# A change to a kernel

A Trainium2 kernel in raw Bass. Each change is traced through the code before it is run; then its result is given, and at the end why.

## The inputs

From the reference program:

~~~python
D_MODEL = 1024
BATCH = 1
SEQ = 512
DEPTH = 2
NORM_EPS = 1e-6
ROPE_BASE = 10000.0
RW_HEADS = 4
RW_HEAD_DIM = 64
RW_DIM = RW_HEADS * RW_HEAD_DIM
RW_DECAY_RANK = 32
RW_A_RANK = 32
RW_V_RANK = 32
RW_GATE_RANK = 64
RW_GN_EPS = 64e-5
RW_IN = 3 * RW_DIM + RW_DECAY_RANK + RW_A_RANK + RW_GATE_RANK
RET_HEADS = 4
RET_HEAD_DIM = 64
RET_DIM = RET_HEADS * RET_HEAD_DIM
RET_CHUNK = 128
RET_IN = 4 * RET_DIM
MLA_HEADS = 8
MLA_NOPE = 64
MLA_ROPE = 32
MLA_V = 64
MLA_Q_RANK = 384
MLA_KV_RANK = 256
MLA_DIM = MLA_HEADS * MLA_V
MLA_IN = MLA_Q_RANK + MLA_KV_RANK + MLA_ROPE
ATTN_BLOCK = 128
IN_DIM = RW_IN + RET_IN + MLA_IN
MIX_DIM = RW_DIM + RET_DIM + MLA_DIM
D_FF = -(-(8 * D_MODEL) // (3 * 256)) * 256
N_EVEN = (DEPTH + 1) // 2
N_ODD = DEPTH // 2
RG_WIDTH = D_MODEL
RG_HEADS = 8
RG_HEAD_DIM = RG_WIDTH // RG_HEADS
RG_CONV = 4
RG_C = 8.0
RG_CONV_LEFT = 2
SC_WIDTH = D_MODEL
SC_CONV = 3
SC_CONV_LEFT = 1
EVEN_IN = 2 * RG_WIDTH + 4 * SC_WIDTH
GLA_HEADS = 4
def setup_inputs(seed=0):
    out = dict(first_inputs(seed))
    for name, value in second_inputs(seed + 1).items():
        if name != "x":
            out[name + "_2"] = value
    return out
def setup_inputs(seed=0):
    import zlib
    import numpy as np
    out = dict(_drawn_inputs(seed))
    spreads = {}
    factors = {'rw_gn_b': 3.125,
     'rw_v0': 28.192,
     'mla_q_norm': 3.71,
     'rg_gate_b_2': 8.0,
     'rw_v1': 6.404,
     'rw_v2': 6.641}
    for name, (base, spread) in spreads.items():
        noise = np.random.default_rng([zlib.crc32(name.encode()), seed]).standard_normal(out[name].shape)
        drawn = base * np.exp(spread * noise) if base else spread * noise
        out[name] = jnp.asarray(drawn.astype(out[name].dtype))
    for name, factor in factors.items():
        out[name] = (out[name] * factor).astype(out[name].dtype)
    return out
~~~

## The kernel

This version passes the check below. Parts that the changes do not touch are left out, as marked.

~~~python
from contextlib import ExitStack
import numpy as np
import concourse.bass as bass
from concourse import mybir
ALU = mybir.AluOpType
ACT = mybir.ActivationFunctionType
F32 = mybir.dt.float32
F32R = mybir.dt.float32r
I32 = mybir.dt.int32
AX_X = mybir.AxisListType.X
P = 128
D = 1024
T = 512
NT = T // P
DT = D // P
DEPTH = 2
EPS = 1e-6
RW_H, RW_HD = 4, 64
RW_DIM = RW_H * RW_HD
RW_HP = RW_DIM // P
RW_PA = 7
RW_GN_EPS = 64e-5
RW_CHUNK = 64
NC = T // RW_CHUNK
HALF_E = float(np.exp(-0.5))
RET_H = 4
MLA_H, MLA_NOPE, MLA_ROPE, MLA_V = 8, 64, 32, 64
MLA_QK = MLA_NOPE + MLA_ROPE
QT, KVT = 3, 2
Q_RANK, KV_RANK = QT * P, KVT * P
MLA_SCALE = MLA_QK ** -0.5
D_FF = 2816
FT = D_FF // P
FH = FT // 2
GLA_H, GLA_DV = 4, 256
GLA_CHUNK = 64
BANKS = 8
SLOTS = 2
SLOT = 2048
NEG = -3.0e38
LEVELS = (2, 4, 8, 16, 32)
GLA_PARTS = ((0, 2), (1, 3), (5,), (4, 6))
PAR = {}
def _par(name, n):
    PAR[name] = (sum(c for _, c in PAR.values()), n)
# ... lines 46 to 55 left out
NPAR = sum(c for _, c in PAR.values())
CON = {}
def _con(name, n):
    CON[name] = (sum(c for _, c in CON.values()), n)
# ... lines 60 to 63 left out
FIRST_CON = 3 * P + 2
# ... lines 65 to 72 left out
NCON = sum(c for _, c in CON.values())
def constants():
    c = np.zeros((P, NCON), np.float32)
    def put(name, a):
        o, n = CON[name]
        c[:, o:o + n] = a
# ... lines 79 to 156 left out
def is_split(name):
    return not name.startswith(("q_up", "kv_up"))
def pack_slabs(x):
    def cols(w, start, n):
        k = w.shape[0] // P
        return np.transpose(w[:, start:start + n].reshape(k, P, n), (1, 0, 2)).reshape(P, k * n)
    def padded(w, start, n, at):
        z = np.zeros((P, w.shape[0] // P, P), np.float32)
        z[:, :, at:at + n] = cols(w, start, n).reshape(P, -1, n)
        return z.reshape(P, -1)
    def tiles(w, *starts):
        return np.concatenate([cols(w, s, P) for s in starts], axis=1)
# ... lines 169 to 213 left out
def pack_gates(x):
    return np.ascontiguousarray(x["rg_gate_w_2"][0].reshape(4, DT, P, P).transpose(2, 1, 0, 3).reshape(P, DT, 4 * P))
def pack_params(x):
    a = np.zeros((P, NPAR), np.float32)
    def put(name, v):
        o, n = PAR[name]
        a[:, o:o + n] = v.reshape(n, P).T
# ... lines 221 to 242 left out
NSMALL = GLR + 2 * T
def pack_small(x):
    a = np.zeros((P, NSMALL), np.float32)
    for l in range(DEPTH):
        o = LORA + l * RW_DIM
        a[0:32, o:o + RW_DIM] = x["rw_w2"][l]
        a[32:64, o:o + RW_DIM] = x["rw_a2"][l]
        a[64:128, o:o + RW_DIM] = x["rw_g2"][l]
    a[:, V1:V1 + 64] = np.transpose(x["rw_v1"][0].reshape(2, P, 32), (1, 0, 2)).reshape(P, 64)
    a[0:32, V2:V2 + RW_DIM] = x["rw_v2"][0]
    for d in range(2):
        a[16 * d:16 * d + 16, GLR + d * T:GLR + (d + 1) * T] = x["gla_w_gate_lr_2"][0, d]
    return a
class Count:
    def __init__(self):
        self.given, self.seen = {}, {}
        self.sem, self.value = None, 0
    def up(self, sem):
        self.given[id(sem)] = self.given.get(id(sem), 0) + 1
        self.sem, self.value = sem, self.given[id(sem)]
        return sem
    def next(self, sem, n=1):
        self.seen[id(sem)] = self.seen.get(id(sem), 0) + n
        return self.seen[id(sem)]
def two_blocks(nc, x_in, pos_in, slabs_in, par_in, small_in, gates_in, con_in, out):
    with ExitStack() as ctx:
        def sb(name, shape, dt=F32):
            return ctx.enter_context(nc.sbuf_tensor(name, shape, dt))
        def sem(name):
            return ctx.enter_context(nc.semaphore(name))
# ... lines 273 to 296 left out
        banks = [ctx.enter_context(nc.psum_tensor(f"bank{i}", [P, T], F32)) for i in range(BANKS)]
        def A(t, n=1):
            return arena[:, t:t + n, :]
        def R(t):
            return arena_split[:, t, :]
        def flat(t, n):
            return arena[:, t:t + n, :].rearrange("p a b -> p (a b)")
        def cst(name):
            o, n = CON[name]
            return con[:, o:o + n]
        def pr(name, m=0):
            o, _ = PAR[name]
            return par[:, o + m:o + m + 1]
# ... lines 310 to 316 left out
        high_ready, parts_ready = sem("high_ready"), sem("parts_ready")
        slab_loaded = [sem(f"slab_loaded{i}") for i in range(SLOTS)]
        psum_ready, act_released, dve_released = sem("psum_ready"), sem("act_released"), sem("dve_released")
# ... lines 320 to 377 left out
        HN_HIGH, HN_LOW = 31, 39
        MIX_ORDER = (4, 5, 6, 7, 2, 3, 0, 1)
        MIX_HIGH = {4: 33, 5: 34, 6: 35, 7: 36, 2: 31, 3: 32, 0: 25, 1: 26}
        EVEN_ORDER = (8, 9, 10, 11, 12, 13, 14, 0, 1, 2, 3, 4, 5, 6, 15, 7)
        FF_HIGH, FF_LOW = list(range(10, 21)), list(range(21, 31)) + [4]
# ... lines 383 to 386 left out
        def rg_a(d):
            return A((30, 47)[d])[:, 0, :]
        def ring_tile(side, n):
            return side[:, n // 4, n % 4 * T:(n % 4 + 1) * T]
        def gla_t(hd, d, i):
            n = 3 * d + i
            return ring_tile(ring_high_plain, n) if hd % 3 == 2 else A((25, 47)[hd % 3] + n)[:, 0, :]
        def gv(j):
            return flat(8 + 2 * j, 2)
        def gla_state(hd, d, n):
            o = (d * 7 + n - 1) * 256
            if hd % 2:
                return flat(35, 7)[:, o:o + 256]
            return ring_low_plain[:, o // SLOT, o % SLOT:o % SLOT + 256]
        GLA_KT, GLA_PT, GLA_O, GLA_SQ, GLA_DEV = 31, 33, 42, 44, 46
        def gla_mix(m):
            return m // 2 + 4 * (m % 2)
        def finished(key):
            return book[key][0] + 1
        def bank(key):
            return banks[book[key][0] % BANKS]
        def taken(key):
            _, who, count = book[key]
            return released[who], count
        block = ctx.enter_context(nc.Block())
        @block.tensor
        def _(pe):
            cnt = Count()
            def group(key, owner):
                n = len(order)
                if n >= BANKS:
                    _, who, count = book[order[n - BANKS]]
                    pe.wait_ge(released[who], count)
                owned[owner].append(key)
                book[key] = (n, owner, len(owned[owner]))
                order.append(key)
                return banks[n % BANKS]
            def slab(name):
                n = slab_index[name]
                slot = n % SLOTS
                pe.wait_ge(slab_loaded[slot], 16 * (n // SLOTS + 1))
                slab_group[n] = len(order)
                return ring[:, slot, :]
            def split_slab(name):
                slab_group[slab_index[name]] = len(order)
                n = split_index[name]
                pe.wait_ge(slab_split, n + 1)
                return ring_high[:, n % SLOTS, :], ring_low[:, n % SLOTS, :]
            def product(out, weight, right, start, stop):
                pe.matmul(out, weight[0], right[0], start=start, stop=False)
                pe.matmul(out, weight[0], right[1], start=False, stop=False)
                return pe.matmul(out, weight[1], right[0], start=False, stop=stop)
            def split_gemm(key, owner, weights, rights, step=None):
                b = group(key, owner)
                for k, (w, r) in enumerate(zip(weights, rights)):
                    if step:
                        step(k)
                    mm = product(b[:, :], w, r, k == 0, k == len(weights) - 1)
                mm.then_inc(psum_ready, 1)
            def parts(highs, lows):
                return [(R(a), R(b)) for a, b in zip(highs, lows)]
            def split_tiles(pair_of_views, first, kt):
                high, low = pair_of_views
                return [(high[:, first + k * P:first + (k + 1) * P], low[:, first + k * P:first + (k + 1) * P])
                        for k in range(kt)]
            def gemm(key, owner, out_rows, weights, rights, step=None, N=T):
                b = group(key, owner)
                for k, (w, r) in enumerate(zip(weights, rights)):
                    if step:
                        step(k)
                    mm = pe.matmul(b[out_rows, 0:N], w, r, start=(k == 0), stop=(k == len(weights) - 1))
                mm.then_inc(psum_ready, 1)
            hn_parts = parts(range(HN_HIGH, HN_HIGH + DT), range(HN_LOW, HN_LOW + DT))
            rows = slice(0, P)
            def wtiles(view, first, kt, m=P):
                return [view[:, first + k * m:first + (k + 1) * m] for k in range(kt)]
            def pair(name, keys, owners, step=None):
                for n, (key, owner) in enumerate(zip(keys, owners)):
                    split_gemm(key, owner, split_tiles(split_slab(name), n * DT * P, DT), hn_parts,
                               step if n == 0 else None)
            def parts_step(k):
                pe.wait_ge(parts_ready, cnt.next(parts_ready))
            def token_major(out, name, j, start, stop):
                high, low = split_slab(name)
                js = slice(j * P, (j + 1) * P)
                for k in range(DT):
                    ks = slice(k * 256, (k + 1) * 256)
                    mm = product(out, tuple(x[:, js] for x in hn_parts[k]), (high[:, ks], low[:, ks]),
                                 start and k == 0, stop and k == DT - 1)
                return mm
            def norm_sum(tag):
                pe.wait_ge(squares_summed, cnt.next(squares_summed))
                gemm(("ss", tag), "act", rows, [cst("ones")], [A(51)[:, 0, :]])
            def latent_norms(l):
                pe.wait_ge(con_loaded, 16)
                pe.wait_ge(small_loaded, 16)
                pe.wait_ge(latent_squares_ready, cnt.next(latent_squares_ready))
                gemm(("mqs", l), "act", rows, [cst("ones")] * QT, [A(m)[:, 0, :] for m in range(QT)])
                gemm(("mkvs", l), "act", rows, [cst("ones")] * KVT, [A(QT + m)[:, 0, :] for m in range(KVT)])
                gemm(("krot", l), "dve", slice(64, 96), [cst("rot_mla")[64:96, :]], [A(30)[64:96, 0, :]])
            def retention_rope(l):
                for i in range(4):
                    pe.wait_ge(*taken(("rqk", l, i)))
                    gemm(("rrot", l, i), "dve", rows, [cst("rot_ret")], [A(17 + i)[:, 0, :]])
            def low_rank(l, n, r):
                w = small[:, LORA + l * RW_DIM:LORA + (l + 1) * RW_DIM]
                for hp in range(2):
                    gemm(("z", l, n, hp), "act", rows, [w[r, hp * P:(hp + 1) * P]], [A(16)[r, 0, :]])
            def decay_and_rate(l):
                pe.wait_ge(lora_ready, cnt.next(lora_ready))
                low_rank(l, 0, slice(0, 32))
                low_rank(l, 1, slice(32, 64))
# ... lines 499 to 604 left out
                def gram(key, owner, left, right, hp, e):
                    b = group(key, owner)
                    r = slice(64 * e, 64 * e + 64)
                    for j in range(NT):
                        mm = pe.matmul(b[:, j * P:(j + 1) * P], A(left + hp)[r, 0, j * P:(j + 1) * P],
                                       A(right + hp)[r, 0, j * P:(j + 1) * P], start=(j == 0), stop=(j == NT - 1))
                    mm.then_inc(psum_ready, 1)
                def tokm(t, j, hd):
                    return flat(t, 2)[:, j * RW_DIM + hd * 64:j * RW_DIM + (hd + 1) * 64]
# ... lines 614 to 678 left out
                def own_scores(n):
                    name, left, hp, e = own[n]
                    gram((name, l, hp, e), "dve", left, Rf, hp, e)
# ... lines 682 to 754 left out
                def out_weights(m):
                    return split_tiles(split_slab(f"out{l}_{m // 2}"), (m % 2) * DT * P, DT)
# ... lines 757 to 784 left out
            def rg_gates(m):
                if m < 2:
                    pe.wait_ge(first_gates_loaded, 16)
                else:
                    pe.wait_ge(gates_loaded, 16)
                pe.wait_ge(conv_ready, cnt.next(conv_ready))
                for n in range(4):
                    w = A(m)[:, 0, n * P:(n + 1) * P]
                    gemm(("gate_ri", m, n // 2, n % 2), "act", rows, [w], [A(19 + m % 2)[:, 0, :]])
            for m in range(DT):
# ... lines 795 to 797 left out
                pair(f"even_gb_zb{m}", [("gb", m), ("zb", m)], ["dve", "act"])
            mix = dict(zip(EVEN_ORDER, parts([HN_HIGH + k for k in EVEN_ORDER], EVEN_ORDER)))
            held = []
            for m in range(2):
                w = split_tiles(split_slab(f"even_out{m}"), 0, 2 * DT)
                bk = group(("eo", m), "act")
                held.append((bk, w))
                for k in EVEN_ORDER[:-2]:
                    if m == 0:
# ... lines 807 to 818 left out
            def square_step(m):
                pe.wait_ge(residual_square_ready, m + 1)
            gemm(("ss", "odd"), "act", rows, [cst("ones")] * DT, [A(m)[:, 0, :] for m in range(DT)], square_step)
            for n in range(4):
                pair(f"odd_qk{n}", [("qk", 2 * n), ("qk", 2 * n + 1)], ["act"] * 2, parts_step if n == 0 else None)
            split_gemm("lr", "act", split_tiles(split_slab("odd_lr"), 0, DT), hn_parts)
            def gla_gates(hd):
                pe.wait_ge(*taken("lr"))
                for d in range(2):
                    gemm(("gz", hd, d), "dve", rows, [small[0:32, GLR + d * T + hd * P:GLR + d * T + (hd + 1) * P]],
                         [A(24)[0:32, 0, :]])
            gla_gates(0)
            gla_gates(1)
            for n in range(4):
                for jj in range(2):
                    b = group(("gv", n, jj), "act")
                    for i in range(2):
                        mm = token_major(b[:, i * 256:(i + 1) * 256], f"odd_v{n}", 2 * jj + i, i == 0, i == 1)
                    slab_group[slab_index[f"odd_v{n}"]] = len(order) - 1
                    mm.then_inc(psum_ready, 1)
            for n in range(4):
                pair(f"odd_r{n}", [("gr", 2 * n), ("gr", 2 * n + 1)], ["act"] * 2)
            def gla_scores(hd):
                pe.wait_ge(gla_inputs_ready, cnt.next(gla_inputs_ready))
                for d in range(2):
                    b = group(("gs", hd, d), "dve")
                    for j in range(NT):
                        js = slice(j * P, (j + 1) * P)
                        mm = pe.matmul(b[:, js], gla_t(hd, d, 2)[:, js], gla_t(hd, d, 1)[:, js], start=(j == 0), stop=(j == NT - 1))
                    mm.then_inc(psum_ready, 1)
                for d in range(2):
                    b = group(("gkt", hd, d), "act")
                    for j in range(NT):
                        js = slice(j * P, (j + 1) * P)
                        mm = pe.transpose(b[:, js], gla_t(hd, d, 0)[:, js], cst("ident"))
                    mm.then_inc(psum_ready, 1)
                for steps in GLA_PARTS:
                    for d in range(2):
                        pe.wait_ge(*taken(("gkt", hd, d)))
                        b = group(("gkv", hd, d, steps), "dve")
                        for i, step in enumerate(steps):
                            c = step if d == 0 else NC - 1 - step
                            j, r = c // 2, slice(64 * (c % 2), 64 * (c % 2) + 64)
                            mm = pe.matmul(b[:, i * 256:(i + 1) * 256], A(GLA_KT + d)[r, 0, j * P:(j + 1) * P],
                                           gv(j)[r, hd * 256:(hd + 1) * 256], start=(i == 0),
                                           stop=(i == len(steps) - 1))
                        mm.then_inc(psum_ready, 1)
            def gla_outputs(hd):
                pe.wait_ge(gla_pt_ready, cnt.next(gla_pt_ready))
                for d in range(2):
                    pe.wait_ge(*taken(("gkv", hd, d, GLA_PARTS[-1])))
                for eh in range(2):
                    b = group(("go", hd, eh), "act")
                    for j in range(NT):
                        js = slice(j * P, (j + 1) * P)
                        pe.matmul(b[:, js], gv(j)[:, hd * 256 + eh * P:hd * 256 + (eh + 1) * P], A(GLA_PT + hd % 2)[:, 0, js],
                                  start=(j == 0), stop=False)
                    for n in range(1, NC):
                        for d in range(2):
                            c = n if d == 0 else NC - 1 - n
                            s = gla_state(hd, d, n)
                            mm = pe.matmul(b[:, c * 64:(c + 1) * 64], s[:, eh * P:(eh + 1) * P],
                                           gla_t(hd, d, 1)[:, c * 64:(c + 1) * 64], start=False,
                                           stop=(n == NC - 1 and d == 1))
                    mm.then_inc(psum_ready, 1)
                for eh in range(2):
                    pe.wait_ge(*taken(("go", hd, eh)))
                gemm(("gss", hd), "act", rows, [cst("ones")] * 2, [A(GLA_SQ + eh)[:, 0, :] for eh in range(2)])
            gla_scores(0)
            gla_gates(2)
            gla_scores(1)
            gla_gates(3)
            gla_outputs(0)
            gla_scores(2)
            gla_outputs(1)
            gla_scores(3)
            gla_outputs(2)
            gla_outputs(3)
            mix = parts([16 + k for k in range(DT)], [gla_mix(k) for k in range(DT)])
            held = []
            for m in range(DT // 2):
                w = split_tiles(split_slab(f"odd_out{m // 2}"), (m % 2) * DT * P, DT)
                bk = group(("oo", m), "act")
                held.append((bk, w))
                for k in range(DT - 2):
                    if m == 0:
                        parts_step(k)
                    product(bk[:, :], w[k], mix[k], k == 0, False)
            for m, (bk, w) in enumerate(held):
                for k in range(DT - 2, DT):
                    if m == 0:
# ... lines 910 to 916 left out
        def _(act):
            cnt = Count()
            f = act.activation
            def copy_out(key, dst, rows=slice(0, P), n=T, scale=1.0, func=ACT.Copy):
                act.wait_ge(psum_ready, finished(key))
                b = bank(key)
                f(dst, b[rows, 0:n], func, scale=scale).then_inc(cnt.up(act_released), 1)
            def squares(source, arrived):
                for m in range(DT):
                    arrived(m)
                    if m >= 2:
                        act.wait_ge(square_used, cnt.next(square_used))
                    f(A(49 + m % 2)[:, 0, :], source(m), ACT.Square).then_inc(cnt.up(square_ready), 1)
                act.wait_ge(square_used, cnt.next(square_used))
            def deviation(key, t, n, eps=0):
                act.wait_ge(psum_ready, finished(key))
                b = bank(key)
                f(A(t)[:, 0, :], b[:, :], ACT.Sqrt, bias=epsilon[:, eps:eps + 1],
                  scale=1.0 / n).then_inc(cnt.up(act_released), 1)
            splits = []
            def prepare(name):
                for n in range(len(splits), min(split_index[name] + 2, len(split_slabs))):
                    slab, cols = plan[slab_index[split_slabs[n]]]
                    at = slab_index[slab]
                    act.wait_ge(slab_loaded[at % SLOTS], 16 * (at // SLOTS + 1))
                    if n >= SLOTS:
                        act.wait_ge(psum_ready, slab_group[slab_index[split_slabs[n - SLOTS]]] + 1)
                    f(ring_high[:, n % SLOTS, 0:cols], ring[:, at % SLOTS, 0:cols],
                      ACT.Copy).then_inc(cnt.up(slab_high_ready), 1)
                    splits.append(slab)
            def high(dst, src):
                f(R(dst), src, ACT.Copy).then_inc(cnt.up(high_ready), 1)
            def hn_highs():
                for m in range(DT):
                    act.wait_ge(value_ready, cnt.next(value_ready))
                    high(HN_HIGH + m, A(47 + m % 2)[:, 0, :])
            h_tile = lambda m: h[:, m, :]
            act.wait_ge(epsilon_ready, cnt.next(epsilon_ready, 4))
            for l in range(DEPTH):
                if l == 0:
                    squares(h_tile, lambda m: act.wait_ge(x_loaded[m // 2], 16))
                prepare(f"in{l}_r")
                deviation(("ss", ("attn", l)), 52, D)
                hn_highs()
                if l == 0:
                    for n in range(2):
                        act.wait_ge(angle_ready, cnt.next(angle_ready))
                        f(trig[:, 2 * n + 1, :], trig[:, 2 * n, :], ACT.Sin).then_inc(cnt.up(act_done), 1)
# ... lines 965 to 982 left out
                prepare(f"in{l}_krope")
                copy_out(("kr", l), A(30)[64:96, 0, :], rows=slice(64, 96))
                act.wait_ge(cnt.sem, cnt.value)
                for m in range(QT + KVT):
# ... lines 987 to 992 left out
                deviation(("mkvs", l), 52, KV_RANK)
                prepare(f"in{l}_rk")
                copy_out(("rqk", l, 2), A(19)[:, 0, :])
                copy_out(("rqk", l, 3), A(20)[:, 0, :])
# ... lines 997 to 1112 left out
                def ff_high(j):
                    act.wait_ge(*taken(("up", l, j)))
                    high(FF_HIGH[j % FH], A(2 + j % 2)[:, 0, :])
# ... lines 1116 to 1182 left out
            def outputs(name, tag, slab_of, base):
                for m in range(DT):
                    prepare(slab_of(m))
                    copy_out((name, m), A(base + m)[:, 0, :])
                    if m >= 2:
                        act.wait_ge(square_used, cnt.next(square_used))
                    act.wait_ge(cnt.sem, cnt.value)
                    f(A(49 + m % 2)[:, 0, :], A(base + m)[:, 0, :], ACT.Square).then_inc(cnt.up(square_ready), 1)
                act.wait_ge(square_used, cnt.next(square_used))
                deviation(("ss", tag), 52, D)
# ... lines 1193 to 1203 left out
            def gla_logs(hd):
                for d in range(2):
                    act.wait_ge(gla_min_ready, cnt.next(gla_min_ready))
                    z = gla_t(hd, d, 1)
                    f(z, z, ACT.Exp, scale=-1.0).then_inc(cnt.up(act_done), 1)
                    act.wait_ge(cnt.sem, cnt.value)
                    f(z, z, ACT.Ln, bias=1.0).then_inc(cnt.up(gla_log_ready), 1)
            def gla_exps(hd):
                for d in range(2):
                    act.wait_ge(gla_cum_ready, cnt.next(gla_cum_ready))
                    cum = gla_t(hd, d, 0)
                    end = RW_CHUNK - 1 if d == 0 else 0
                    f(gla_t(hd, d, 1), cum, ACT.Exp, scale=1 / 16.0).then_inc(cnt.up(act_done), 1)
                    f(gla_t(hd, d, 2), cum, ACT.Exp, scale=-1 / 16.0).then_inc(cnt.up(act_done), 1)
                    f(gla_dec[:, hd % 3, d, :], cum.rearrange("p (c t) -> p c t", t=GLA_CHUNK)[:, :, end],
                             ACT.Exp, scale=1 / 16.0).then_inc(cnt.up(gla_exps_ready), 1)
# ... lines 1220 to 1231 left out
            for m in range(8):
                if m < 6:
                    prepare(f"odd_r{m // 2}")
                copy_out(("gr", m), A(16 + m)[:, 0, :], func=ACT.Silu)
            def gla_kt(hd):
                for d in range(2):
                    copy_out(("gkt", hd, d), A(GLA_KT + d)[:, 0, :])
            def gla_out(hd):
                for eh in range(2):
                    act.wait_ge(psum_ready, finished(("go", hd, eh)))
                    b = bank(("go", hd, eh))
                    if hd and eh == 0:
                        act.wait_ge(gla_o_used, cnt.next(gla_o_used))
                    f(A(GLA_O + eh)[:, 0, :], b[:, :], ACT.Copy).then_inc(cnt.up(act_done), 1)
                    f(A(GLA_SQ + eh)[:, 0, :], b[:, :], ACT.Square).then_inc(cnt.up(act_released), 1)
                deviation(("gss", hd), GLA_DEV, GLA_DV)
            def gla_highs(hd):
                act.wait_ge(gla_mix_ready, cnt.next(gla_mix_ready))
                for m in (2 * hd, 2 * hd + 1):
                    high(16 + m, A(gla_mix(m))[:, 0, :])
            gla_kt(0)
            gla_kt(1)
            gla_logs(2)
            gla_exps(2)
            gla_out(0)
            gla_logs(3)
            gla_kt(2)
            gla_exps(3)
            gla_out(1)
            gla_highs(0)
            gla_kt(3)
            gla_out(2)
            gla_highs(1)
            prepare("odd_out0")
            gla_highs(2)
            gla_out(3)
            gla_highs(3)
            outputs("oo", "odd_post", lambda m: f"odd_out{m // 2}", 8)
        @block.vector
        def _(dve):
            cnt = Count()
            tt, stt, ts, cp = dve.tensor_tensor, dve.scalar_tensor_tensor, dve.tensor_scalar, dve.tensor_copy
            MUL, ADD, SUB, MAX, MIN = ALU.mult, ALU.add, ALU.subtract, ALU.max, ALU.min
            def sum_squares(before=None):
                acc = A(51)[:, 0, :]
                for m in range(DT):
                    if before:
                        before(m)
                    dve.wait_ge(square_ready, cnt.next(square_ready))
# ... lines 1281 to 1287 left out
            def invert(key, t):
                dve.wait_ge(*taken(key))
                dve.reciprocal(A(t)[:, 0, :], A(t)[:, 0, :]).then_inc(cnt.up(dve_done), 1)
                dve.wait_ge(cnt.sem, cnt.value)
            splits = []
            def prepare(name):
                for n in range(len(splits), min(split_index[name] + 2, len(split_slabs))):
                    slab, cols = plan[slab_index[split_slabs[n]]]
                    at = slab_index[slab] % SLOTS
                    dve.wait_ge(slab_high_ready, cnt.next(slab_high_ready))
                    tt(ring_low[:, n % SLOTS, 0:cols], ring[:, at, 0:cols], ring_high[:, n % SLOTS, 0:cols].bitcast(F32),
                       SUB).then_inc(cnt.up(slab_split), 1)
                    splits.append(slab)
            def low(dst, src, high):
                dve.wait_ge(high_ready, cnt.next(high_ready))
                tt(R(dst), src, R(high).bitcast(F32), SUB).then_inc(cnt.up(parts_ready), 1)
            def norm(tag, gain):
                invert(("ss", tag), 52)
                for m in range(DT + 1):
                    if m < DT:
                        if m > 1:
                            dve.wait_ge(cnt.sem, cnt.value)
                        stt(A(47 + m % 2)[:, 0, :], h[:, m, :], gain(m), A(52)[:, 0, :], MUL,
                            MUL).then_inc(cnt.up(value_ready), 1)
                    if m:
                        low(HN_LOW + m - 1, A(47 + (m - 1) % 2)[:, 0, :], HN_HIGH + m - 1)
                dve.wait_ge(cnt.sem, cnt.value)
            for n, eps in enumerate((EPS, RW_GN_EPS, 0.0, EPS * EPS)):
                dve.memset(epsilon[:, n:n + 1], eps).then_inc(cnt.up(epsilon_ready), 1)
            dve.wait_ge(par_loaded, 16)
            for l in range(DEPTH):
                o, n = PAR[f"mu{l}"]
                ts(omu[:, l, :], par[:, o:o + n], -1.0, 1.0, MUL, ADD).then_inc(cnt.up(dve_done), 1)
                o, n = PAR[f"k_a{l}"]
                ts(oka[:, l, :], par[:, o:o + n], -1.0, 1.0, MUL, ADD).then_inc(cnt.up(dve_done), 1)
            o, n = PAR["final_norm"]
            o2, _ = PAR["even_pre"]
            tt(both_gains[:, :], par[:, o:o + n], par[:, o2:o2 + n], MUL).then_inc(cnt.up(dve_done), 1)
# ... lines 1326 to 1347 left out
            for l in range(DEPTH):
# ... lines 1349 to 1352 left out
                if l == 0:
                    dve.wait_ge(pos_loaded, 16)
                    dve.wait_ge(ones_loaded, 16)
                    TWO_PI = 2 * np.pi
# ... lines 1357 to 1359 left out
                    MAGIC = 1.5 * 2.0 ** 23
# ... lines 1361 to 1363 left out
                    for n in range(2):
# ... lines 1365 to 1372 left out
                        for c in (C1, C2, C3):
                            stt(ang, turns, -c, ang, MUL, ADD).then_inc(cnt.up(dve_done), 1)
                            dve.wait_ge(cnt.sem, cnt.value)
                        ts(ang, ang, 3.1415925, -3.1415925, MIN, MAX).then_inc(cnt.up(angle_ready), 1)
# ... lines 1377 to 1383 left out
                for m in range(RW_PA):
# ... lines 1385 to 1390 left out
                    dve.wait_ge(cnt.sem, cnt.value)
                    stt(dst, praw[:, o:o + T], pr(f"mu{l}", m), dst, MUL, ADD).then_inc(cnt.up(praw_used), 1)
                cp(stat[:, 0, 0:1], stat[:, 1, 0:1]).then_inc(cnt.up(shifted_ready), 1)
                for n in ("mq12", "mkv", "krope", "rq"):
                    prepare(f"in{l}_{n}")
                dve.wait_ge(psum_ready, finished(("krot", l)))
                b = bank(("krot", l))
                kr, tmp = A(30)[64:96, 0, :], A(5)[64:96, 0, :]
                tt(tmp, b[64:96, :], sin_m[64:96], MUL).then_inc(cnt.up(dve_released), 1)
                tt(kr, kr, cos_m[64:96], MUL).then_inc(cnt.up(dve_done), 1)
                dve.wait_ge(cnt.sem, cnt.value)
                tt(kr, kr, tmp, ADD).then_inc(cnt.up(krope_ready), 1)
                prepare(f"in{l}_rk")
                dve.wait_ge(con_loaded, 16)
                invert(("mqs", l), 51)
                for m in range(QT):
                    stt(A(25 + m)[:, 0, :], A(25 + m)[:, 0, :], pr(f"q_norm{l}", m), A(51)[:, 0, :], MUL, MUL).then_inc(cnt.up(dve_done), 1)
                invert(("mkvs", l), 52)
                for m in range(KVT):
                    stt(A(28 + m)[:, 0, :], A(28 + m)[:, 0, :], pr(f"kv_norm{l}", m), A(52)[:, 0, :],
                               MUL, MUL).then_inc(cnt.up(latent_ready if m == KVT - 1 else dve_done), 1)
                prepare(f"in{l}_rg")
                for i in range(4):
                    dve.wait_ge(psum_ready, finished(("rrot", l, i)))
                    b = bank(("rrot", l, i))
                    x, tmp = A(17 + i)[:, 0, :], A(4 + i)[:, 0, :]
                    tt(tmp, b[:, :], sin_r, MUL).then_inc(cnt.up(dve_released), 1)
                    tt(x, x, cos_r, MUL).then_inc(cnt.up(dve_done), 1)
                    dve.wait_ge(cnt.sem, cnt.value)
                    tt(x, x, tmp, ADD).then_inc(cnt.up(ret_rope_ready if i == 3 else dve_done), 1)
                dve.wait_ge(cnt.sem, cnt.value)
                if l == 0:
                    o, n = PAR["lam"]
                    lam = par[:, o:o + n]
# ... lines 1425 to 1445 left out
                    dve.wait_ge(cnt.sem, cnt.value)
                    stt(splus[:, :], splus[:, :], 2.0, y, MUL, MUL).then_inc(cnt.up(dve_done), 1)
                    dve.wait_ge(cnt.sem, cnt.value)
                    tt(splus[:, :], splus[:, :], mx, ADD).then_inc(cnt.up(dve_done), 1)
# ... lines 1450 to 1462 left out
                for hp in range(2):
                    dve.wait_ge(*taken(("z", l, 0, hp)))
                    dve.tensor_tensor_scan(A(27 + hp)[:, 0, :], cst("carry"), A(25 + hp)[:, 0, :], 0.0, MUL, ADD).then_inc(cnt.up(dve_done), 1)
                dve.wait_ge(cnt.sem, cnt.value)
                tt(A(25, 2), A(27, 2), A(25, 2), SUB).then_inc(cnt.up(decay_summed), 1)
                for u in range(MLA_H * NT + 3):
                    if u < MLA_H * NT:
# ... lines 1470 to 1472 left out
                        diag = b[:, i * P:(i + 1) * P]
                        tt(diag, diag, cst("causal"), ADD).then_inc(cnt.up(dve_done), 1)
                        dve.wait_ge(cnt.sem, cnt.value)
                        dve.tensor_reduce(stat[:, 0, u:u + 1], b[:, 0:(i + 1) * P], AX_X, MAX).then_inc(cnt.up(dve_done), 1)
# ... lines 1477 to 1498 left out
                def removal_key():
                    for hp in range(2):
                        dve.wait_ge(*taken(("kks", l, hp)))
                        ts(A(31 + hp)[:, 0, :], A(31 + hp)[:, 0, :], 1e-12, None, MAX).then_inc(cnt.up(dve_done), 1)
                    dve.wait_ge(cnt.sem, cnt.value)
                    for hp in range(2):
                        invert(("kks", l, hp), 31 + hp)
                        stt(A(31 + hp)[:, 0, :], k_(hp), pr(f"k_k{l}", hp), A(31 + hp)[:, 0, :], MUL, MUL).then_inc(cnt.up(dve_done), 1)
                def keys():
                    for hp in range(2):
                        a = A(29 + hp)[:, 0, :]
                        dve.wait_ge(*taken(("z", l, 1, hp)))
                        ts(A(37 + hp)[:, 0, :], a, pr(f"k_a{l}", hp), oka[:, l, hp:hp + 1], MUL, ADD).then_inc(cnt.up(dve_done), 1)
                        dve.wait_ge(cnt.sem, cnt.value)
                        tt(k_(hp), k_(hp), A(37 + hp)[:, 0, :], MUL).then_inc(cnt.up(dve_done), 1)
                        tt(a, a, A(31 + hp)[:, 0, :], MUL).then_inc(cnt.up(dve_done), 1)
                        dve.wait_ge(cnt.sem, cnt.value)
                        stt(A(37 + hp)[:, 0, :], r_(hp), pr(f"r_k{l}", hp), k_(hp), MUL, MUL).then_inc(cnt.up(bonus_product_ready if hp else dve_done), 1)
                def decayed():
                    dve.wait_ge(decays_ready, cnt.next(decays_ready, 4))
                    for hp in range(2):
                        stt(A(33 + hp)[:, 0, :], A(31 + hp)[:, 0, :], -1.0, A(33 + hp)[:, 0, :], MUL, MUL).then_inc(cnt.up(dve_done), 1)
                    dve.wait_ge(cnt.sem, cnt.value)
                    tt(A(29, 2), A(29, 2), A(35, 2), MUL).then_inc(cnt.up(dve_done), 1)
# ... lines 1523 to 1556 left out
                def bc(name):
                    return cst(name)[:, None, :].broadcast_to((P, NT, P))
                def four(ap):
                    return ap.rearrange("p (j t) -> p j t", t=P)
# ... lines 1561 to 1585 left out
                U = A(31, 2).rearrange("p a (j d) -> p (a j) d", d=RW_DIM)
                SA = A(27, 2).rearrange("p a (j d) -> p (a j) d", d=RW_DIM)
                dve.wait_ge(*taken(("U", l, 1)))
                def own_scores(n):
                    hp, e, name, to = n // 4, n // 2 % 2, ("RB", "RK")[n % 2], (17, 21)[n % 2]
                    dve.wait_ge(psum_ready, finished((name, l, hp, e)))
                    b = bank((name, l, hp, e))
                    tt(four(A(to + 2 * hp + e)[:, 0, :]), four(b[:, :]), bc("upper"), MUL).then_inc(cnt.up(dve_released), 1)
# ... lines 1594 to 1627 left out
                for hp in range(2):
                    dve.wait_ge(psum_ready, finished(("ymean", l, hp)))
                    b = bank(("ymean", l, hp))
                    y = A(49 + hp)[:, 0, :]
                    stt(y, b[:, :], -1.0 / RW_HD, y, MUL, ADD).then_inc(cnt.up(dve_released), 1)
                for hp in range(2):
                    invert(("yvar", l, hp), 51 + hp)
                    y = A(49 + hp)[:, 0, :]
                    stt(y, y, pr(f"gn_w{l}", hp), A(51 + hp)[:, 0, :], MUL, MUL).then_inc(cnt.up(dve_done), 1)
                    dve.wait_ge(cnt.sem, cnt.value)
                    stt(y, y, pr(f"gn_b{l}", hp), A(37 + hp)[:, 0, :], ADD, ADD).then_inc(cnt.up(dve_done), 1)
                    dve.wait_ge(cnt.sem, cnt.value)
                    tt(A(hp)[:, 0, :], y, A(39 + hp)[:, 0, :], MUL).then_inc(cnt.up(mix_rw_ready if hp else dve_done), 1)
# ... lines 1641 to 1646 left out
                def ff_low(j):
                    low(FF_LOW[j % FH], A(2 + j % 2)[:, 0, :], FF_HIGH[j % FH])
# ... lines 1649 to 1671 left out
            for m in range(DT):
                stt(h[:, m, :], h[:, m, :], pr("final_norm", m), A(28)[:, 0, :], MUL, MUL).then_inc(cnt.up(dve_done), 1)
            xa, xg = flat(16, 3)[:, 0:T + 3], flat(16, 3)[:, T + 3:2 * T + 5]
            dve.memset(xa[:, 0:2], 0.0).then_inc(cnt.up(dve_done), 1)
# ... lines 1676 to 1679 left out
            def gated(m):
# ... lines 1681 to 1685 left out
                for d in range(2):
                    dve.wait_ge(conv_padded, cnt.next(conv_padded))
                    t = A(48 + d)[:, 0, :]
                    stt(t, A(26 + 2 * d)[:, 0, :], 1.0, t, ADD, MUL).then_inc(cnt.up(sqrt_ready), 1)
                for d in range(2):
                    dve.wait_ge(ebuf_used, cnt.next(ebuf_used))
# ... lines 1692 to 1701 left out
            for m in range(DT):
# ... lines 1703 to 1706 left out
                for k in range(1, 4):
                    dve.wait_ge(cnt.sem, cnt.value)
                    stt(ua, xa[:, k:k + T], pr("conv_w", k * DT + m), ua, MUL, ADD).then_inc(cnt.up(conv_ready if k == 3 else dve_done), 1)
                c, yb = A(24)[:, 0, :], A(DT + m)[:, 0, :]
                prepare(f"even_xb_gc{m}")
# ... lines 1712 to 1717 left out
                for k in range(1, 3):
                    dve.wait_ge(cnt.sem, cnt.value)
                    stt(c, xg[:, k:k + T], pr("sc_w", k * DT + m), c, MUL, ADD).then_inc(cnt.up(dve_done), 1)
                dve.wait_ge(cnt.sem, cnt.value)
                prepare(f"even_gb_zb{m}")
# ... lines 1723 to 1729 left out
            for k in EVEN_ORDER:
                low(k, A(k)[:, 0, :], HN_HIGH + k)
            def post_norm(tag, gain, signal, slab_of, base):
                sum_squares(lambda m: prepare(slab_of(m)))
                invert(("ss", tag), 52)
                scaled = []
                for m in range(DT + 1):
                    if m < DT:
                        y = A(base + m)[:, 0, :]
                        stt(y, y, pr(gain, m), A(52)[:, 0, :], MUL, MUL).then_inc(cnt.up(dve_done), 1)
                        scaled.append(cnt.value)
                    if m:
                        dve.wait_ge(dve_done, scaled[m - 1])
                        tt(h[:, m - 1, :], h[:, m - 1, :], A(base + m - 1)[:, 0, :], ADD).then_inc(cnt.up(signal), 1)
# ... lines 1744 to 1747 left out
            prepare("odd_lr")
            def gla_inputs(hd):
                for d in range(2):
                    dve.wait_ge(psum_ready, finished(("gz", hd, d)))
                    b = bank(("gz", hd, d))
                    g, z = gla_t(hd, d, 0), gla_t(hd, d, 1)
                    ts(g, b[:, :], pr("b_gate", d * GLA_H + hd), 0.0, ADD, MIN).then_inc(cnt.up(dve_done), 1)
                    ts(z, b[:, :], pr("b_gate", d * GLA_H + hd), 0.0, ADD, MAX).then_inc(cnt.up(dve_released), 1)
                    dve.wait_ge(cnt.sem, cnt.value)
                    tt(z, z, g, SUB).then_inc(cnt.up(gla_min_ready), 1)
            def gla_cum(hd):
                for d in range(2):
                    dve.wait_ge(gla_log_ready, cnt.next(gla_log_ready))
                    g, z, cum = gla_t(hd, d, 0), gla_t(hd, d, 1), gla_t(hd, d, 2)
                    tt(cum, g, z, SUB).then_inc(cnt.up(dve_done), 1)
                    dve.wait_ge(cnt.sem, cnt.value)
                    step = slice(None) if d == 0 else slice(None, None, -1)
                    dve.tensor_tensor_scan(g[:, step], cst("carry"), cum[:, step], 0.0, MUL, ADD).then_inc(cnt.up(gla_cum_ready), 1)
            def gla_decayed(hd):
                for d in range(2):
                    dve.wait_ge(gla_exps_ready, cnt.next(gla_exps_ready))
                    kst, q, k = (gla_t(hd, d, i) for i in range(3))
                    dve.wait_ge(*taken(("qk", 7)))
                    tt(q, q, A(hd)[:, 0, :], MUL).then_inc(cnt.up(dve_done), 1)
                    tt(k, k, A(4 + hd)[:, 0, :], MUL).then_inc(cnt.up(dve_done), 1)
                    dve.wait_ge(cnt.sem, cnt.value)
                    end = gla_dec[:, hd % 3, d, :, None].broadcast_to((P, NC, GLA_CHUNK))
                    ch = lambda ap: ap.rearrange("p (c t) -> p c t", t=GLA_CHUNK)
                    tt(ch(kst), ch(k), end, MUL).then_inc(cnt.up(gla_inputs_ready if d else dve_done), 1)
            def bc4(name):
                return cst(name)[:, None, :].broadcast_to((P, NT, P))
            def gla_states(hd):
                f4 = lambda ap: ap.rearrange("p (j t) -> p j t", t=P)
                pt = A(GLA_PT + hd % 2)[:, 0, :]
                backward = A(47)[:, 0, :] if hd == 3 else ring_tile(ring_high_plain, 6)
                if hd == 0:
                    dve.wait_ge(psum_ready, finished(("gr", 7)))
                dve.wait_ge(psum_ready, finished(("gs", hd, 0)))
                b = bank(("gs", hd, 0))
                tt(f4(pt), f4(b[:, :]), bc4("upper"), MUL).then_inc(cnt.up(dve_released), 1)
                dve.wait_ge(psum_ready, finished(("gs", hd, 1)))
                b = bank(("gs", hd, 1))
                tt(f4(backward), f4(b[:, :]), bc4("lower"), MUL).then_inc(cnt.up(dve_released), 1)
                dve.wait_ge(cnt.sem, cnt.value)
                tt(pt, pt, backward, ADD).then_inc(cnt.up(gla_pt_ready), 1)
                for parts in (GLA_PARTS[0:2], GLA_PARTS[2:4]):
                    kv = {}
                    for steps in parts:
                        for d in range(2):
                            dve.wait_ge(psum_ready, finished(("gkv", hd, d, steps)))
                            b = bank(("gkv", hd, d, steps))
                            for i, step in enumerate(steps):
                                kv[d, step] = b[:, i * 256:(i + 1) * 256], step == steps[-1]
                    for step in sorted({step for steps in parts for step in steps}):
                        dve.wait_ge(cnt.sem, cnt.value)
                        for d in range(2):
                            c = step if d == 0 else NC - 1 - step
                            fresh, last = kv[d, step]
                            new = gla_state(hd, d, step + 1)
                            if step:
                                ins = stt(new, gla_state(hd, d, step), gla_dec[:, hd % 3, d, c:c + 1], fresh, MUL, ADD)
                            else:
                                ins = cp(new, fresh)
                            if last:
                                ins.then_inc(cnt.up(dve_released), 1)
                            else:
                                ins.then_inc(cnt.up(dve_done), 1)
                dve.wait_ge(cnt.sem, cnt.value)
            def gla_gated(hd):
                invert(("gss", hd), GLA_DEV)
                for eh in range(2):
                    o = A(GLA_O + eh)[:, 0, :]
                    stt(o, o, pr("gla_norm", eh), A(GLA_DEV)[:, 0, :], MUL, MUL).then_inc(cnt.up(dve_done), 1)
                dve.wait_ge(cnt.sem, cnt.value)
                for eh in range(2):
                    m = 2 * hd + eh
                    tt(A(gla_mix(m))[:, 0, :], A(GLA_O + eh)[:, 0, :], A(16 + m)[:, 0, :], MUL).then_inc(cnt.up(gla_mix_ready if eh else dve_done), 1)
                dve.wait_ge(cnt.sem, cnt.value)
                cp(stat[:, 0, 0:1], stat[:, 1, 0:1]).then_inc(cnt.up(gla_o_used), 1)
            def gla_lows(hd):
                for m in (2 * hd, 2 * hd + 1):
                    low(gla_mix(m), A(gla_mix(m))[:, 0, :], 16 + m)
            for n in range(4):
                prepare(f"odd_v{n}")
                if n % 2 == 0:
                    gla_inputs(n // 2)
                    gla_cum(n // 2)
                else:
                    gla_decayed(n // 2)
            for m in range(3):
                prepare(f"odd_r{m}")
            gla_states(0)
            gla_inputs(2)
            gla_states(1)
            gla_cum(2)
            gla_decayed(2)
            gla_gated(0)
            gla_inputs(3)
            gla_states(2)
            gla_cum(3)
            gla_decayed(3)
            gla_gated(1)
            gla_lows(0)
            gla_states(3)
            gla_gated(2)
            gla_lows(1)
            prepare("odd_out0")
            gla_lows(2)
            gla_gated(3)
            gla_lows(3)
# ... lines 1858 to 1931 left out
def kernel(**inputs):
# ... lines 1933 to 1945 left out
    args = [nc.dram_tensor(k, a.shape, mybir.dt.from_np(a.dtype), kind="ExternalInput").ap() for k, a in arrays.items()]
    out = nc.dram_tensor("out", (P, DT, T), F32, kind="ExternalOutput").ap()
# ... lines 1948 to 1952 left out
~~~

## The check

Each version is built for the chip and then run in the instruction-level simulator with its race detector on. The run must end, and the outputs must be finite and agree with the reference within bounds. A version can fail by a data race, a semaphore race, a deadlock, NaN or inf, wrong values, a read of memory that it has not written, or a refusal by the build. The simulator fills memory that was never written with NaN and refuses most reads of bytes that still belong to an earlier tile.

## Change 1, to the kernel above

~~~diff
--- before.py
+++ after.py
@@ -838,6 +838,10 @@
                     mm.then_inc(psum_ready, 1)
             for n in range(4):
                 pair(f"odd_r{n}", [("gr", 2 * n), ("gr", 2 * n + 1)], ["act"] * 2)
+            def gla_squares(hd):
+                for eh in range(2):
+                    pe.wait_ge(*taken(("go", hd, eh)))
+                gemm(("gss", hd), "act", rows, [cst("ones")] * 2, [A(GLA_SQ + eh)[:, 0, :] for eh in range(2)])
             def gla_scores(hd):
                 pe.wait_ge(gla_inputs_ready, cnt.next(gla_inputs_ready))
                 for d in range(2):
@@ -852,6 +856,8 @@
                         js = slice(j * P, (j + 1) * P)
                         mm = pe.transpose(b[:, js], gla_t(hd, d, 0)[:, js], cst("ident"))
                     mm.then_inc(psum_ready, 1)
+                if hd >= 2:
+                    gla_squares(hd - 2)
                 for steps in GLA_PARTS:
                     for d in range(2):
                         pe.wait_ge(*taken(("gkt", hd, d)))
@@ -881,9 +887,6 @@
                                            gla_t(hd, d, 1)[:, c * 64:(c + 1) * 64], start=False,
                                            stop=(n == NC - 1 and d == 1))
                     mm.then_inc(psum_ready, 1)
-                for eh in range(2):
-                    pe.wait_ge(*taken(("go", hd, eh)))
-                gemm(("gss", hd), "act", rows, [cst("ones")] * 2, [A(GLA_SQ + eh)[:, 0, :] for eh in range(2)])
             gla_scores(0)
             gla_gates(2)
             gla_scores(1)
@@ -893,7 +896,9 @@
             gla_outputs(1)
             gla_scores(3)
             gla_outputs(2)
+            gla_squares(2)
             gla_outputs(3)
+            gla_squares(3)
             mix = parts([16 + k for k in range(DT)], [gla_mix(k) for k in range(DT)])
             held = []
             for m in range(DT // 2):
@@ -1244,6 +1249,7 @@
                         act.wait_ge(gla_o_used, cnt.next(gla_o_used))
                     f(A(GLA_O + eh)[:, 0, :], b[:, :], ACT.Copy).then_inc(cnt.up(act_done), 1)
                     f(A(GLA_SQ + eh)[:, 0, :], b[:, :], ACT.Square).then_inc(cnt.up(act_released), 1)
+            def gla_deviation(hd):
                 deviation(("gss", hd), GLA_DEV, GLA_DV)
             def gla_highs(hd):
                 act.wait_ge(gla_mix_ready, cnt.next(gla_mix_ready))
@@ -1254,17 +1260,21 @@
             gla_logs(2)
             gla_exps(2)
             gla_out(0)
+            gla_kt(2)
+            gla_deviation(0)
             gla_logs(3)
-            gla_kt(2)
             gla_exps(3)
             gla_out(1)
+            gla_kt(3)
+            gla_deviation(1)
             gla_highs(0)
-            gla_kt(3)
             gla_out(2)
+            gla_deviation(2)
             gla_highs(1)
             prepare("odd_out0")
             gla_highs(2)
             gla_out(3)
+            gla_deviation(3)
             gla_highs(3)
             outputs("oo", "odd_post", lambda m: f"odd_out{m // 2}", 8)
         @block.vector
@@ -1841,8 +1851,9 @@
             gla_states(1)
             gla_cum(2)
             gla_decayed(2)
+            dve.wait_ge(psum_ready, finished(("go", 0, 1)))
+            gla_inputs(3)
             gla_gated(0)
-            gla_inputs(3)
             gla_states(2)
             gla_cum(3)
             gla_decayed(3)
~~~

### Trace

1. Hunks in order.
   - PE: new `gla_squares(hd)` waits for both `go` releases and emits `gss` from A(44), A(45).
   - PE: `gla_scores(hd)` calls `gla_squares(hd - 2)` after `gkt` when hd >= 2.
   - PE: `gla_outputs` loses its `gss` tail; heads 2 and 3 get explicit calls.
   - ACT: `deviation` (A(46)) leaves `gla_out` for `gla_deviation`. `gla_kt(2)` precedes `gla_deviation(0)` and `gla_logs(3)`; `gla_kt(3)` precedes `gla_deviation(1)` and `gla_highs(0)`.
   - DVE: a wait on `psum_ready` for `("go", 0, 1)`, then `gla_inputs(3)` ahead of `gla_gated(0)`.

2. Group numbers, counting gs0 as 0: gs0 0-1, gkt0 2-3, gkv0 4-11, gz2 12-13, gs1 14-15, gkt1 16-17, gkv1 18-25, gz3 26-27, go0 28-29. New: gs2 30-31, gkt2 32-33, gss0 34, gkv2 35-42, go1 43-44, gs3 45-46, gkt3 47-48, gss1 49, gkv3 50-57, go2 58-59, gss2 60, go3 61-62, gss3 63. The total stays 64, so later `len(order)` values for `slab_group` do not shift.

3. Does each release still match its key? `taken` uses the position in `owned`. The PE's "act" list is go0 x2, gkt2 x2, gss0, go1 x2, gkt3 x2, gss1, go2 x2, gss2, go3 x2, gss3. ACT raises `act_released` in out0, kt2, dev0, out1, kt3, dev1, out2, dev2, out3, dev3. These agree item by item. The "dve" list has gkv1, gz3, gs2; DVE runs states(1), inputs(3), states(2), which agrees.

4. Can gss0 deadlock? Group 34 waits for group 26, gz3 d0, which `gla_inputs(3)` releases. Had gated(0) come first, it would wait on gss0, which waits on gz3: a cycle. The moved `gla_inputs(3)` needs only go(0,1) at 29, whose bank needs 21, released in states(1), already past on DVE. Group 35 needs 27, also from inputs(3). `taken(("go", 0, eh))` comes from out0, before kt2 on ACT. No cycle forms here.

5. Middle part: 38 needs gs2 d0 (30), released early in states(2), which follows gated(0). Gated(0) needs dev0, dev0 needs 34, and kt2 before it needs 33. Groups 40-41 need kt2, 42 needs dev0; all are reached. `gla_logs(3)` waits on inputs(3), `gla_exps(3)` on cum(3) after states(2), and states(2) needs nothing from ACT later than dev0.

6. Head 3: gs3 waits for decayed(3). gss1 at 49 needs 41, released in states(2), and go1 released by out1. Out1 waits `gla_o_used` from gated(0). Gated(1) needs dev1, after kt3 (needs 48, bank 40 released). gkv3 53 and 54 need gs3, from states(3); 57 needs 49, from dev1. Lows(0) before states(3) needs highs(0), after dev1. The cycle question closes again. At the end, gss2 60 needs 52 and go3 needs 53-54, all in states(3).

7. Does inputs(3) overwrite live bytes? `gla_t(3, d, i)` has 3 % 3 = 0, so A(25)-A(30), head 0's tiles. The last readers are the state matmuls of `gla_outputs(0)` on `gla_t(0, d, 1)`. Group go(0,1) is the later one, and its last matmul carries the increment; the Trainium skill's TensorE page states that matmuls complete in program order. `dve.wait_ge(psum_ready, finished(("go", 0, 1)))` therefore covers them, and the earlier gs0 and gkt0 reads. Cum(3) and exps(3) write later still.

8. A(44)-A(45): is the square overwritten before the delayed gss? Out1 waits `gla_o_used` before its first write; that increment follows gated(0), whose `invert` waits `taken(("gss", 0))`. Heads 2 and 3 repeat this through gated(1) and gated(2). A(42)-A(43) and A(46) share the same fence: dev1 follows out1 on ACT, after gated(0) has read A(46).

9. A(31)-A(32): kt2 waits for gkt2, after gkv1 on the PE; kt3 waits for gkt3, after gkv2. A(33) and the ring_low states of head 0 are rewritten by states(2), after the go(0,1) wait. States(3) rewrites A(34) and A(35)-A(41) after gated(1), thus after go1 and gss1.

10. Is `ring_high` reused too early by `prepare("odd_out0")`? It still follows out2, which waited for both go2 groups, the last readers of `gla_t(2, d, 1)`. `gla_dec[:, 0]` is rewritten by exps(3), after DVE's states(0). Highs(0) waits `gla_mix_ready` as before.

11. Semaphore producers: `gla_min_ready`, `gla_o_used` and `gla_mix_ready` rise only on DVE, with their own order intact, and `psum_ready` only on PE. `cnt.sem` waits: gated(0) after inputs(3) starts with `invert`, which raises and waits its own `dve_done`. Operands of the moved instructions are unchanged.

12. Forecast: pass. The riskiest access is the earlier overwrite of A(25)-A(30) by `gla_inputs(3)`, closed by the added go(0,1) wait; the bank dependence of gss0 on gz3 is closed by placing inputs(3) before gated(0). The left-out lines do not bear on either.

Verdict before the run: it passes the check (chance of passing: 93 in 100).

### Result

The version passed the check.

## Why change 1 passed

A near version deadlocked:

~~~text
DeadlockException: Deadlock detected!
simulate(): machine quiescent with 37 timeline(s) still parked — deadlock:
  core 0 I-10757: parked on SemWait { wait: SyncWait { sync_type: semaphore, id: 119, ant_name: Some("dve_released"), wait_mode: sem_ge_imm, wait_value: Some(475), wait_reg: None }, receive_overhead_ns: 29 }
  core 0 I-13305: parked on SemWait { wait: SyncWait { sync_type: semaphore, id: 117, ant_name: Some("psum_ready"), wait_mode: sem_ge_imm, wait_value: Some(905), wait_reg: None }, receive_overhead_ns: 8 }
[cut]
~~~

From that version to this one:

~~~diff
--- before.py
+++ after.py
@@ -955,5 +955,5 @@
                 for m in range(DT):
                     act.wait_ge(value_ready, cnt.next(value_ready))
-                    high(HN_HIGH + m, A(47 + m % 4)[:, 0, :])
+                    high(HN_HIGH + m, A(47 + m % 2)[:, 0, :])
             h_tile = lambda m: h[:, m, :]
             act.wait_ge(epsilon_ready, cnt.next(epsilon_ready, 4))
@@ -1314,14 +1314,12 @@
             def norm(tag, gain):
                 invert(("ss", tag), 52)
-                lows = []
                 for m in range(DT + 1):
                     if m < DT:
-                        if m > 3:
-                            dve.wait_ge(parts_ready, lows[m - 4])
-                        stt(A(47 + m % 4)[:, 0, :], h[:, m, :], gain(m), A(52)[:, 0, :], MUL,
+                        if m > 1:
+                            dve.wait_ge(cnt.sem, cnt.value)
+                        stt(A(47 + m % 2)[:, 0, :], h[:, m, :], gain(m), A(52)[:, 0, :], MUL,
                             MUL).then_inc(cnt.up(value_ready), 1)
                     if m:
-                        low(HN_LOW + m - 1, A(47 + (m - 1) % 4)[:, 0, :], HN_HIGH + m - 1)
-                        lows.append(cnt.value)
+                        low(HN_LOW + m - 1, A(47 + (m - 1) % 2)[:, 0, :], HN_HIGH + m - 1)
                 dve.wait_ge(cnt.sem, cnt.value)
             for n, eps in enumerate((EPS, RW_GN_EPS, 0.0, EPS * EPS)):
@@ -1413,4 +1411,5 @@
                 dve.wait_ge(cnt.sem, cnt.value)
                 tt(kr, kr, tmp, ADD).then_inc(cnt.up(krope_ready), 1)
+                prepare(f"in{l}_rk")
                 dve.wait_ge(con_loaded, 16)
                 invert(("mqs", l), 51)
@@ -1421,5 +1420,4 @@
                     stt(A(28 + m)[:, 0, :], A(28 + m)[:, 0, :], pr(f"kv_norm{l}", m), A(52)[:, 0, :],
                                MUL, MUL).then_inc(cnt.up(latent_ready if m == KVT - 1 else dve_done), 1)
-                prepare(f"in{l}_rk")
                 prepare(f"in{l}_rg")
                 for i in range(4):
@@ -1854,6 +1852,7 @@
             gla_cum(2)
             gla_decayed(2)
+            dve.wait_ge(psum_ready, finished(("go", 0, 1)))
+            gla_inputs(3)
             gla_gated(0)
-            gla_inputs(3)
             gla_states(2)
             gla_cum(3)
~~~

The change moves `gss` for head 0 to group 34 of the attention section (counting gs0 as 0), after `gkt2`. With `BANKS = 8`, `group` first waits for the release of group 26, which is `("gz", 3, 0)`. Only `gla_inputs(3)` gives that release. If `gla_gated(0)` came first, its `invert(("gss", 0), GLA_DEV)` would wait for ACT's `deviation`. ACT would wait for `gss`, and `gss` would wait for `gla_inputs(3)`, which stands behind `gla_gated(0)` on the same queue. The rule comes from the code: a bank is handed out only after its previous owner's count is reached.

The near version had that order and stopped. It also differed in the scratch rotation of `norm` and in the place of `prepare(f"in{l}_rk")`, and neither touches this cycle. One instruction was parked on `dve_released` 475 and another on `psum_ready` 905. These are likely PE at the `gss` group and a waiter for that product; the message names neither.

Here `gla_inputs(3)` runs first. That makes it overwrite A(25), A(26), A(28) and A(29), of which head 0's `go` matmuls still read A(26) and A(29) through `gla_t(0, d, 1)`. The line `dve.wait_ge(psum_ready, finished(("go", 0, 1)))` holds it back until the last `go` matmul of head 0 is complete, and the TensorE page says matmuls complete in program order. That wait cannot join the cycle: the bank of group 29 needs group 21, already released in `gla_states(1)`, and the other waits of `gla_outputs(0)` are met by then too. The order without the wait was not run.

On a chip. No chip run of this version is shown, and a pass in the simulator leaves that open.

The trace in hindsight. The forecast was right. Step 4 decided it: it found the bank dependence of group 34 on group 26 and the cycle that `gla_gated(0)` first would close. Step 7 closed the price of the move, the early overwrite of head 0's tiles. The group numbers recount correctly: gss0 34, gss1 49, gss2 60, gss3 63, 64 groups in all. One detail is too wide: step 12 has `gla_inputs(3)` overwrite A(25)-A(30), but it writes only `gla_t(3, d, 0)` and `gla_t(3, d, 1)`, which are A(25), A(26), A(28) and A(29); `gla_cum(3)` is the first to write A(27) and A(30). The added wait covers both, so the forecast stands. The pass settles, for the simulator, the circular-wait questions of steps 4 to 6 and the reuse questions of steps 7 to 10. No step rested on a left-out line.

To carry over. When a product is moved later in a rotation of eight PSUM banks, find the group eight places earlier and check that its release does not stand, on the releasing engine, behind a wait for the moved product. If that release is moved forward to fix it, check the last reader of every buffer it now overwrites sooner.
